# A change to a kernel

A Trainium2 kernel in Tile for eight cores. Each change is traced through the code before it is run; then its result is given, and at the end why.

## The inputs

From the reference program:

~~~python
D_MODEL = 1024
BATCH = 1
SEQ = 512
DEPTH = 2
DEC_BATCH = 1
DEC_SEQ = 512
PAST_LEN = 128
N_MIXERS = 2
N_A_LAYERS = (DEPTH + 1) // 2
N_B_LAYERS = DEPTH // 2
HEAD_DIM = 64
DILATION_PAIRS = ((128, 1), (512, 4), (2048, 16))
N_GROUPS_A = len(DILATION_PAIRS)
HEADS_PER_GROUP = 4
N_HEADS_A = N_GROUPS_A * HEADS_PER_GROUP
ATTN_WIDTH = N_HEADS_A * HEAD_DIM
CHUNK = 128
GATE_WIDTH = D_MODEL
N_SPATIAL_GROUPS = 8
SPATIAL_GROUP_WIDTH = GATE_WIDTH // N_SPATIAL_GROUPS
D_FF = 2816
CONV_WIDTH = 3
EPS = 1e-6
NEG_INF = -1e30
kernel_name = 'hybrid_dilated_attn_chunk_gmlp_encoder'
_drawn_inputs = setup_float32
def setup_float32(seed: int = 0) -> dict:
    key = jax.random.key(0)
    ks = jax.random.split(key, 18)
    f32 = jnp.float32
    def nrm(k, shape, scale):
        return jax.random.normal(k, shape, f32) * scale
    def gain(k, shape):
        return 1.0 + 0.02 * jax.random.normal(k, shape, f32)
    return {
        'x_prompt': nrm(ks[0], (BATCH, SEQ, D_MODEL), 1.0),
        'x_sample': nrm(ks[1], (DEC_BATCH, DEC_SEQ, D_MODEL), 1.0),
        'attn_norm_g': gain(ks[2], (N_A_LAYERS, D_MODEL)),
        'attn_w_qkv': nrm(ks[3], (N_A_LAYERS, D_MODEL, 3 * ATTN_WIDTH), D_MODEL ** -0.5),
        'attn_q_norm_g': gain(ks[4], (N_A_LAYERS, HEAD_DIM)),
        'attn_k_norm_g': gain(ks[5], (N_A_LAYERS, HEAD_DIM)),
        'attn_w_o': nrm(ks[6], (N_A_LAYERS, ATTN_WIDTH, D_MODEL), ATTN_WIDTH ** -0.5),
        'gmlp_norm_g': gain(ks[7], (N_B_LAYERS, D_MODEL)),
        'gmlp_w_in': nrm(ks[8], (N_B_LAYERS, D_MODEL, 2 * GATE_WIDTH), D_MODEL ** -0.5),
        'gmlp_v_norm_g': gain(ks[9], (N_B_LAYERS, GATE_WIDTH)),
        'gmlp_w_spatial': nrm(ks[10], (N_B_LAYERS, N_SPATIAL_GROUPS, CHUNK, CHUNK), CHUNK ** -0.5),
        'gmlp_b_spatial': gain(ks[11], (N_B_LAYERS, N_SPATIAL_GROUPS, CHUNK)),
        'gmlp_w_out': nrm(ks[12], (N_B_LAYERS, GATE_WIDTH, D_MODEL), GATE_WIDTH ** -0.5),
        'ffn_norm_g': gain(ks[13], (DEPTH, D_MODEL)),
        'ffn_w_up': nrm(ks[14], (DEPTH, D_MODEL, 2 * D_FF), D_MODEL ** -0.5),
        'ffn_conv_w': nrm(ks[15], (DEPTH, CONV_WIDTH, 2 * D_FF), CONV_WIDTH ** -0.5),
        'ffn_conv_b': nrm(ks[16], (DEPTH, 2 * D_FF), 0.02),
        'ffn_w_down': nrm(ks[17], (DEPTH, D_FF, D_MODEL), D_FF ** -0.5),
    }
def setup_float32(seed=0):
    import zlib
    import numpy as np
    out = dict(_drawn_inputs(seed))
    spreads = {}
    factors = {'attn_norm_g': 8.0,
     'attn_q_norm_g': 8.0,
     'attn_k_norm_g': 8.0,
     'gmlp_norm_g': 3.43,
     'gmlp_v_norm_g': 24.827,
     'gmlp_b_spatial': 24.855,
     'ffn_conv_b': 11.968,
     'ffn_norm_g': 8.0}
    for name, (base, spread) in spreads.items():
        noise = np.random.default_rng([zlib.crc32(name.encode()), seed]).standard_normal(out[name].shape)
        drawn = base * np.exp(spread * noise) if base else spread * noise
        out[name] = __import__('jax').numpy.asarray(drawn.astype(out[name].dtype))
    for name, factor in factors.items():
        out[name] = (out[name] * factor).astype(out[name].dtype)
    return out
def setup_inputs():
    return {k: jnp.asarray(v).astype(jnp.bfloat16) for k, v in setup_float32(0).items()}
~~~

## The kernel

This version passes the check below. Parts that the changes do not touch are left out, as marked.

~~~python
import ml_dtypes
import numpy as np
from concourse import bass, mybir
from concourse.kernels.custom_comms.operand import DstId, remote_transfer
from concourse.libnrt import (
    TRN2_NUM_CORES_PER_NODE as NODE,
    PhysicalAddress,
    get_dma_mask_from_physical,
    logical_to_physical_core_id,
)
BF = mybir.dt.bfloat16
F32 = mybir.dt.float32
F16 = mybir.dt.float16
OP = mybir.AluOpType
AF = mybir.ActivationFunctionType
ENG = mybir.EngineType
AX = mybir.AxisListType
EPS = 1e-6
PHYS = [[logical_to_physical_core_id(lg, nid, trn_type="TRN2") for lg in range(NODE)] for nid in range(2)]
def input_shard_spec():
    return {"ffn_w_down": (None, "hbm", None)}
def _tables():
# ... lines 23 to 33 left out
    for i in range(4):
        for g in range(3):
            sl[i, :, g] = slopes[g * 4 + i]
    ident = np.eye(128, dtype=np.float32)
    cst = np.concatenate([ident, nd], axis=1).astype(ml_dtypes.bfloat16)
    return cst, sl
def kernel(tc, ins, outs):
    nc = tc.nc
    PE, ACT, DVE, POOL, SP = nc.tensor, nc.scalar, nc.vector, nc.gpsimd, nc.sync
    cst_np, sl_np = _tables()
    cst_d = nc.inline_tensor(cst_np, name="cst_tab")
    sl_d = nc.inline_tensor(sl_np, name="slope_tab")
    pid = SP.partition_id()
    hh = pid & 1
    head = pid & 3
    pid_g = POOL.partition_id()
    bq_g = (pid_g >> 1) & 1
    from contextlib import ExitStack
    with ExitStack() as es:
        sb = es.enter_context(tc.sbuf_pool(name="sb", bufs=1))
        psx = es.enter_context(ExitStack())
        ps_ = [psx.enter_context(tc.psum_pool(name="ps", bufs=1))]
        p1n = [3]
        def T(shape, dt=BF, name=None, bufs=None, pool=None, tag=None):
            kw = {}
            if bufs is not None:
                kw["bufs"] = bufs
            if tag is not None:
                kw["tag"] = tag
            return (pool or sb).tile(list(shape), dt, name=name, **kw)
        def P1(shape, dt=F32, name="p1"):
            return ps_[0].tile(list(shape), dt, name=name, tag="b1", bufs=p1n[0])
        def warm(n):
            pt = ps_[0].tile([128, 4, 128], F32, name="pwm", tag="wm", bufs=1)
            for _ in range(n):
                PE.matmul(pt[:], ones32[:], ones32[:].unsqueeze(1).to_broadcast([128, 4, 128]), start=True, stop=True)
        def P2(shape, dt=F32, name="p2"):
            return ps_[0].tile(list(shape), dt, name=name, tag="b2", bufs=2)
# ... lines 72 to 79 left out
        cst = T([128, 10 * 128], name="cst")
        ident = cst[:, 0:128]
        nd = cst[:, 128:]
        ident16 = T([128, 128], F16, name="ident16")
        ones32 = T([128, 128], name="ones32")
        ones1 = T([128, 1], name="ones1")
        mhalf = T([128, 24], F32, name="mhalf")
        wsT = T([128, 4, 128], name="wsT")
        gv = T([128, 512], name="gv")
        gcol = T([128, 4, 8], F32, name="gcol")
        qkcol = T([128, 2], F32, name="qkcol")
        bscol = T([128, 4], F32, name="bscol")
# ... lines 92 to 94 left out
        NS = 24
        cc = es.enter_context(
            tc.collective(
                replica_groups=[list(range(8))],
# ... lines 99 to 104 left out
        def arms(engines=(ENG.Pool,)):
            for arm in tc.SwitchCoreId(list(engines), n=2 * NODE):
                phys = PHYS[arm.node_id_4 & 1]
                lg = arm.logical
                yield arm, lg % 8, lg - lg % 8, phys
        def xfer(arm, phys, base, dst_rank, src, dst, sem, engines=None):
            pd = phys[base + dst_rank]
            pa = PhysicalAddress.from_phys(pd)
            m = get_dma_mask_from_physical(arm.pa.phys, pd)
            if engines is not None:
                m &= engines
            return remote_transfer(
# ... lines 117 to 119 left out
                src=src,
                dst=dst,
            )
        def send_pair(dst, src):
            sem = free_sems.pop(0)
            for arm, r, base, phys in arms():
                cc.remote_dma_fused([xfer(arm, phys, base, r ^ 1, src, dst, sem)])
            return sem
        order = tc.manual_schedule(engines={ENG.PE, ENG.Activation, ENG.DVE, ENG.Pool, ENG.SP})
        es.enter_context(order)
        ap_ = ExitStack()
        at = ap_.enter_context(tc.sbuf_pool(name="at", bufs=1))
        lp = [at]
        xn = T([128, 4, 1024], name="xn", pool=at)
        wqk = T([128, 8, 6, 64], name="wqk", pool=at)
        wvr = T([128, 8, 3, 64], name="wvr", pool=at)
        wgq = T([128, 8, 384], F16, name="wgq", pool=at)
        wgv = T([128, 8, 192], F16, name="wgv", pool=at)
        wo = T([128, 2, 3, 1024], name="wo", pool=at)
        xT = T([128, 8, 512], name="xT", pool=at)
        xown = T([128, 8, 256], name="xown", pool=at)
        grow = T([8, 4, 128], name="grow", pool=at)
        qkrow = T([2, 64], name="qkrow", pool=at)
        ACT.dma_start(out=cst[:, 0:128], in_=cst_d[:, 0:128])
        def load_x(bs):
            with tc.If(pid < 4) as cnd:
                for b in bs:
                    SP.dma_start(out=xn[:, b], in_=ins["x_prompt"][0].rearrange("(p b) d -> p b d", b=4)[:, b])
            with cnd.Else():
                for b in bs:
                    SP.dma_start(out=xn[:, b], in_=ins["x_sample"][0].rearrange("(p b) d -> p b d", b=4)[:, b])
        wq_v = ins["attn_w_qkv"][0].rearrange("(k p) (s i d) -> p k s i d", p=128, i=4, d=64)
        load_x((0, 1))
        slope = T([128, 3], F32, name="slope", pool=at)
        SP.dma_start(out=slope[:], in_=sl_d[bass.ds(head, 1)][0])
        for k in range(4):
            SP.dma_start(out=wqk[:, k], in_=wq_v[:, k, 0:6, bass.ds(head, 1), :])
        load_x((2,))
        ACT.dma_start(out=grow[:, 0], in_=ins["attn_norm_g"][0].rearrange("(k p) -> k p", p=128))
        for j, nm in enumerate(("attn_q_norm_g", "attn_k_norm_g")):
            ACT.dma_start(out=qkrow[j : j + 1, :], in_=ins[nm][0:1, :])
        ACT.dma_start(out=grow[:, 1], in_=ins["gmlp_norm_g"][0].rearrange("(k p) -> k p", p=128))
        ACT.dma_start(out=grow[:, 2:4], in_=ins["ffn_norm_g"].rearrange("l (k p) -> k l p", p=128))
        for k in range(4, 8):
            SP.dma_start(out=wqk[:, k], in_=wq_v[:, k, 0:6, bass.ds(head, 1), :])
        load_x((3,))
        for g in range(3):
            SP.dma_start(out=wvr[:, :, g], in_=wq_v[:, :, 6 + g, bass.ds(head, 1), :].rearrange("p k i d -> p k (i d)"))
        SP.dma_start(out=cst[:, 128:], in_=cst_d[:, 128:])
        bsrow = T([4, 128], name="bsrow", pool=at)
        SP.dma_start(out=bsrow[:], in_=ins["gmlp_b_spatial"][0][bass.ds(hh * 4, 4), :])
        crow = [T([11, 4, 2, 128], name=f"crow{l}", pool=at) for l in range(2)]
        for l in range(2):
            for t in range(3):
                cv = ins["ffn_conv_w"][l, t].rearrange("(s e m c) -> m s e c", s=2, e=2, m=11)
                SP.dma_start(out=crow[l][:, t], in_=cv[:, :, bass.ds(hh, 1), :])
            cv = ins["ffn_conv_b"][l].rearrange("(s e m c) -> m s e c", s=2, e=2, m=11)
            SP.dma_start(out=crow[l][:, 3], in_=cv[:, :, bass.ds(hh, 1), :])
        wo_v = ins["attn_w_o"][0].rearrange("(g j r) d -> r j g d", g=3, j=2)
        for j in range(2):
            for g in range(3):
                SP.dma_start(out=wo[:, j, g], in_=wo_v[:, j, g])
        GROUPS = [(0, 2), (2, 2), (4, 2), (6, 2), (8, 2), (10, 1)]
        def load_up_group(l, gi, gate=None):
            v = ins["ffn_w_up"][l].rearrange("(k p) (s f) -> p k s f", p=128, s=2)
            m0, n = GROUPS[gi]
            pairt = []
            for s in range(2):
                w = T([128, 8, n * 128], name=f"wup{l}_{m0}_{s}", tag="wup", bufs=12)
                if gate is not None:
                    gate.memset(w[:, 0:8:4, 0:1], 0.0)
                for k0 in (0, 4):
                    SP.dma_start(out=w[:, k0 : k0 + 4], in_=v[:, k0 : k0 + 4, s, bass.ds(hh * 1408 + m0 * 128, n * 128)])
                pairt.append(w)
            return pairt
        wup0 = [load_up_group(0, 0), load_up_group(0, 1)]
        DVE.memset(ones32[:], 32.0)
        DVE.memset(ones1[:], 1.0)
        DVE.memset(mhalf[:], -0.5)
        for l in range(2):
            POOL.memset(halo[l][:], 0.0)
        dummy = T([128, 1], name="dummy")
        DVE.memset(dummy[:], 0.0)
        ACT.activation(dummy[:], dummy[:], AF.Exp)
        warm(12)
        ssx = T([128, 4], F32, name="ssx", pool=at)
        qn = [T([128, 6, 64], F16, name=f"qn{b}", pool=at) for b in range(4)]
        vn_ = [T([128, 192], name=f"v{b}", pool=at) for b in range(4)]
        qkT = T([64, 2, 3, 4, 128], F16, name="qkT", pool=at)
        s6s = [T([128, 6], F32, name=f"s6{b}", pool=at) for b in range(4)]
        pws = [T([128, 6], F32, name=f"pws{b}", pool=at) for b in range(4)]
        ee = T([128, 4], F32, name="ee", pool=at)
        vx = T([128, 4], F32, name="vx", pool=at)
        vpw = T([128, 4], F32, name="vpw", pool=at)
        xTv = xT[:].rearrange("p k (u b) -> p k b u", b=4)
        def x_transpose(b):
            for hf in range(2):
                pt = (P2 if hf or b == 3 else P1)([128, 4, 128], BF, name=f"pxT{b}{hf}")
                for k in range(4):
                    PE.transpose(pt[:, k], xn[:, b, (4 * hf + k) * 128 : (4 * hf + k + 1) * 128], ident)
                if hf == 0:
                    DVE.tensor_copy(xTv[:, 0:4, b], pt[:])
                else:
                    ACT.copy(xTv[:, 4:8, b], pt[:])
        def x_square(b):
            jk = xown[:, 4 * (b // 2) : 4 * (b // 2) + 4].rearrange("p a t -> p (a t)")
            ACT.activation(jk, xn[:, b], AF.Square, accum_out=ssx[:, b : b + 1])
        def col_transpose(dst, row, n):
            pt = P1([128, 8], BF, name="pcol")
            cols = row.shape[1]
            PE.transpose(pt[:cols, :n], row, ident[:n, :n])
            DVE.tensor_copy(dst, pt[:cols, :n])
        def gain_consts():
            pt = P1([128, 4, 8], BF, name="pcolg")
            for j in range(1, 4):
                PE.transpose(pt[:, j], grow[:, j], ident[:8, :8])
            DVE.tensor_copy(gcol[:, 1:4], pt[:, 1:4])
        pq = [None] * 4
        def qk_mm(bs, mid=None, mk=4):
            for b in bs:
                pq[b] = P1([128, 6, 64], name=f"pqk{b}") if b < 3 else ps_[0].tile([128, 6, 64], F32, name="pqk3", tag="wm", bufs=1)
            for k in range(8):
                for b in bs:
                    PE.matmul(pq[b][:].rearrange("p a d -> p (a d)"), xTv[:, k, b], wgq[:, k], start=(k == 0), stop=(k == 7))
                if k == mk and mid is not None:
                    mid()
        sqt_ = [None] * 4
        def qk_sq(b):
            sqt_[b] = T([128, 6, 64], F32, name=f"sqq{b}", pool=at, tag="sqq", bufs=2)
            ACT.activation(sqt_[b][:], pq[b][:], AF.Square)
        def qk_stat(b):
            DVE.tensor_scalar(ee[:, b : b + 1], ssx[:, b : b + 1], 64 * EPS / 1024, 64 * EPS * EPS, op0=OP.mult, op1=OP.add)
            DVE.tensor_reduce(s6s[b][:], sqt_[b][:], AX.X, OP.add)
            DVE.tensor_scalar(s6s[b][:], s6s[b][:], ee[:, b : b + 1], None, op0=OP.add)
        def qk_pow(b, t=None):
            c = slice(0, 6) if t is None else slice(3 * t, 3 * t + 3)
            POOL.tensor_tensor(pws[b][:, c], s6s[b][:, c], mhalf[:, c], op=OP.pow)
        qraw = [None] * 4
        qr_t = T([128, 4, 3, 64], F32, name="qr_t", tag="x13")
        def q_raw(b):
            qraw[b] = qr_t[:, b - 1]
            ACT.copy(qraw[b], pq[b][:, 0:3])
        def qk_norm(b, t=None):
            c = slice(0, 6) if t is None else slice(3 * t, 3 * t + 3)
            n = c.stop - c.start
            src = qraw[b] if t == 0 and qraw[b] is not None else pq[b][:, c]
            DVE.tensor_tensor(qn[b][:, c], src, pws[b][:, c].unsqueeze(2).to_broadcast([128, n, 64]), op=OP.mult)
        pvv = [None, None]
        def v_mm(b):
            if b % 2 == 0:
                pvv[b // 2] = P1([128, 2, 192], name=f"pvv{b}") if b == 0 else ps_[0].tile([128, 2, 192], F32, name="pvv2", tag="wm", bufs=1)
            for k in range(8):
                PE.matmul(pvv[b // 2][:, b % 2], xTv[:, k, b], wgv[:, k], start=(k == 0), stop=(k == 7))
        def qk_t(b, t):
            pt = (P1, P2)[t]([64, 3, 128], F16, name=f"pqkT{b}{t}")
            for a in range(3):
                PE.transpose(pt[:, a], qn[b][:, 3 * t + a], ident16[:])
            if t == 0 and b == 2:
                ACT.activation(qkT[:, 0, :, b], pt[:], AF.Copy, scale=qkcol[0:64, 0:1])
            elif t == 0:
                DVE.tensor_scalar(qkT[:, 0, :, b], pt[:], qkcol[0:64, 0:1], None, op0=OP.mult)
            else:
                ACT.copy(qkT[:, 1, :, b], pt[:])
        stage = [T([64, 2, 3, 128], name=f"stage{c}", pool=at) for c in range(2)]
        Pr, Zs, Dz, PTs, Ss = [None] * 4, [None] * 4, [None] * 4, [None] * 4, [None] * 4
        def s_parts(b):
            S = Ss[b]
            return [
                (S[:, 0:512], qkT[:, 0, 0, b], qkT[:, 1, 0].rearrange("p a c -> p (a c)"), nd[:, (3 - b) * 128 : (7 - b) * 128]),
                (S[:, 512:640], qkT[:, 0, 1, b], qkT[:, 1, 1, b], nd[:, 7 * 128 : 8 * 128]),
                (S[:, 640:768], qkT[:, 0, 2, b], qkT[:, 1, 2, b], nd[:, 8 * 128 : 9 * 128]),
            ]
        def bias(b):
            Ss[b] = P2([128, 768], name=f"S{b}")
            for g, (o, q, k, n) in enumerate(s_parts(b)):
                PE.matmul(o, dhi[:, g], n, start=(g < 2), stop=False)
        def scores(b):
            for g, (o, q, k, n) in enumerate(s_parts(b)):
                PE.matmul(o, q, k, start=False, stop=(g != 1))
        def smax(b):
            S = Ss[b]
            nm = T([128, 1], F32, name=f"nm{b}", pool=at)
            Zs[b] = T([128, 1], F32, name=f"zs{b}", pool=at)
            DVE.tensor_reduce(nm[:], S[:], AX.X, OP.max, negate=True)
            Pr[b] = T([128, 768], name=f"pr{b}", pool=at, tag="pr", bufs=2)
            ACT.activation(Pr[b][:], S[:], AF.Exp, bias=nm[:], scale=1.0, accum_out=Zs[b][:])
        def inv_z(b):
            rz = T([128, 1], F32, name=f"rz{b}", pool=at)
            DVE.reciprocal(rz[:], Zs[b][:])
            Dz[b] = T([128, 128], F16, name=f"dz{b}", pool=at, tag="dz", bufs=2)
            DVE.tensor_scalar(Dz[b][:], ident16[:], rz[:], 32.0, op0=OP.mult, op1=OP.mult)
        def ptr(b):
            pt = [P1([128, 3, 128], name=f"pPT{b}_{e}") for e in range(2)]
            PTs[b] = T([128, 6, 128], name=f"PT{b}", pool=at, tag="PT", bufs=2)
            for j in range(6):
                PE.matmul(pt[j // 3][:, j % 3], Pr[b][:, j * 128 : (j + 1) * 128], Dz[b][:], start=True, stop=True)
            ACT.copy(PTs[b][:, 0:3], pt[0][:])
            DVE.tensor_copy(PTs[b][:, 3:6], pt[1][:])
        def pv(b):
            po = P1([64, 3, 128], name=f"po{b}")
            for j in range(4):
                PE.matmul(po[:, 0], vn_[j][:, 0:64], PTs[b][:, j], start=(j == 0), stop=(j == 3))
            PE.matmul(po[:, 1], vn_[b][:, 64:128], PTs[b][:, 4], start=True, stop=True)
            PE.matmul(po[:, 2], vn_[b][:, 128:192], PTs[b][:, 5], start=True, stop=True)
            o = stage[b // 2][:].rearrange("d h g (u v) -> d v g h u", v=2)[:, b & 1]
            if b == 2:
                ACT.copy(o, po[:].rearrange("d g (h u) -> d g h u", h=2))
            else:
                DVE.tensor_copy(o, po[:].rearrange("d g (h u) -> d g h u", h=2))
        def send_o(c):
# ... lines 330 to 336 left out
                            arm, phys, base, (r & 4) + j,
                            stage[c][:, j >> 1],
                            oT[(i % 2) * 64 : (i % 2) * 64 + 64, i // 2, c],
                            sem,
                            engines=0x1111 << j,
                        )
                    )
                cc.remote_dma_fused(ts)
            return sem
        x_transpose(0)
        DVE.tensor_copy(ident16[:], ident)
        col_transpose(gcol[:, 0], grow[:, 0], 8)
        x_transpose(1)
        col_transpose(qkcol[0:64, :], qkrow[:], 2)
        DVE.tensor_scalar(qkcol[0:64, 0:1], qkcol[0:64, 0:1], qkcol[0:64, 1:2], 8.0, op0=OP.mult, op1=OP.mult)
        gain_consts()
        x_square(0)
        x_square(1)
        x_square(2)
        def wgq_scale(k0, k1):
            for k in range(k0, k1):
                DVE.tensor_scalar(wgq[:, k], wqk[:, k].rearrange("p a d -> p (a d)"), gcol[:, 0, k : k + 1], None, op0=OP.mult)
        def wgv_scale(k0, k1, eng=DVE):
            for k in range(k0, k1):
                eng.tensor_scalar(wgv[:, k], wvr[:, k].rearrange("p a d -> p (a d)"), gcol[:, 0, k : k + 1], None, op0=OP.mult)
        dhi = T([128, 3, 128], F16, name="dhi", pool=at)
        for g in range(3):
            POOL.tensor_scalar(dhi[:, g], ident, slope[:, g : g + 1], None, op0=OP.mult)
        wgq_scale(0, 8)
        qk_mm((0, 1), lambda: x_transpose(2))
        qk_sq(0)
        qk_sq(1)
        qk_stat(0)
        qk_pow(0)
        qk_mm((2,), lambda: x_transpose(3), 1)
        qk_stat(1)
        qk_pow(1, 1)
        wgv_scale(0, 8)
        qk_sq(2)
        x_square(3)
        qk_stat(2)
        qk_pow(2, 1)
        qk_norm(0)
        qk_mm((3,))
        qk_sq(3)
        qk_stat(3)
        qk_pow(3, 1)
        q_raw(1)
        q_raw(2)
        qk_t(0, 1)
        qk_norm(1, 1)
        v_mm(0)
        DVE.tensor_scalar(vx[:], ssx[:], 1024 * EPS, None, op0=OP.add)
        qk_pow(1, 0)
        POOL.tensor_tensor(vpw[:], vx[:], mhalf[:, 0:4], op=OP.pow)
        qk_norm(2, 1)
        qk_t(0, 0)
        qk_t(1, 1)
        qk_t(2, 1)
        qk_norm(3, 1)
        qk_t(3, 1)
        q_raw(3)
        bias(0)
        qk_pow(2, 0)
        qk_pow(3, 0)
        for h in range(2):
            for q in range(2):
                POOL.tensor_copy(xown[:, 4 * q : 4 * q + 4, h * 128 : h * 128 + 128], xT[:, 4 * q : 4 * q + 4, bass.ds(bq_g * 256 + h * 128, 128)])
        pw_ = {}
        x1T = T([128, 8, 256], name="x1T", tag="x13")
        xo_v = xown[:].rearrange("p k (u c v) -> p k c u v", c=2, v=2)
        def w_o(c, dh, pool=None):
            pt = P1([128, 4, 128], name=f"pwo{c}{dh}")
            pw_[c, dh] = pt
            for e in range(4):
                d = 4 * dh + e
                for j in range(2):
                    for g in range(3):
                        PE.matmul(
                            pt[:, e], wo[:, j, g, d * 128 : (d + 1) * 128], oT[:, j, c, g],
                            start=(j == 0 and g == 0), stop=False,
                        )
                PE.matmul(pt[:, e].rearrange("p (u v) -> p u v", v=2), ident, xo_v[:, d, c], start=False, stop=True)
        def cat(t, c):
            return t.rearrange("p (u c v) -> p c u v", c=2, v=2)[:, c]
        def x1_out(c, dh, F):
            pt = pw_[c, dh]
            xg = F.xg
            if dh == 1:
                x1c = xn[:, 2 + c, 0:512].rearrange("p (k t) -> p k t", k=4)
            sq = F.sq_half(c, dh)
            ds_ = slice(4 * dh, 4 * dh + 4)
            o = x1T[:, ds_].rearrange("p d (u c v) -> p c d u v", c=2, v=2)[:, c]
            if dh == 0:
                src = pt
                ACT.activation(sq, pt[:], AF.Square)
            else:
                src = x1c
                DVE.tensor_copy(x1c, pt[:])
                DVE.tensor_tensor(sq, x1c, x1c, op=OP.mult)
            for e in range(4):
                d = 4 * dh + e
                i = src[:, e].rearrange("p (u v) -> p u v", v=2)
                dst = cat(xg[:, d, 1:257], c)
                if dh == 0:
                    ACT.activation(dst, i, AF.Copy, scale=gcol[:, 2, d : d + 1])
                else:
                    DVE.tensor_scalar(dst, i, gcol[:, 2, d : d + 1], None, op0=OP.mult)
            if dh == 0:
                ACT.copy(o, pt[:].rearrange("p d (u v) -> p d u v", v=2))
            else:
                POOL.tensor_copy(o, x1c.rearrange("p d (u v) -> p d u v", v=2))
        NR = 4
        class Ffn:
            def __init__(self, l, xg, hT, gT, X, wup):
                self.l, self.xg, self.hT, self.gT, self.X, self.wup = l, xg, hT, gT, X, wup
                self.raw, self.yr, self.sqt, self.pn = {}, {}, [None, None], None
            def w_of(self, m, s):
                gi = m // 2
                return self.wup[gi][s], m - GROUPS[gi][0]
            def raw_mm(self, m, cols, new):
                for s in range(2):
                    if new:
                        self.raw[m, s] = P1([128, 256], name=f"pr{self.l}_{m}_{s}")
                    w, mi = self.w_of(m, s)
                    for k in range(8):
                        PE.matmul(
                            cols(self.raw[m, s][:]), w[:, k, mi * 128 : (mi + 1) * 128], cols(self.xg[:, k, 1:257]),
                            start=(k == 0), stop=(k == 7),
                        )
            def raw_save(self, m):
                for s in range(2):
                    y = T([128, 258], name=f"yr{self.l}_{m}_{s}", pool=lp[0], tag=f"yr{m}{s}", bufs=1)
                    POOL.memset(y[:, 0:258:257], 0.0)
                    ACT.copy(y[:, 1:257], self.raw[m, s][:])
                    self.yr[m, s] = y
            def sq_half(self, c, dh):
                if dh == 0:
                    self.sqt[c] = xn[:, c].rearrange("p (k t) -> p k t", k=8)
                return self.sqt[c][:, 4 * dh : 4 * dh + 4]
            def sq(self, c):
                X = self.X[:, :, c * 128 : (c + 1) * 128]
                self.sqt[c] = T([128, 8, 128], name=f"sqf{self.l}{c}", pool=lp[0], tag=f"sq{c}", bufs=1)
                DVE.tensor_tensor(self.sqt[c][:], X, X, op=OP.mult)
            def pss(self, c):
                if self.pn is None:
                    self.pn = P1([128, 2], name=f"pn{self.l}")
                for k in range(8):
                    PE.matmul(self.pn[:, c : c + 1], self.sqt[c][:, k], ones1[:], start=(k == 0), stop=(k == 7))
            def rstd(self):
                l = self.l
                sse = T([128, 2], F32, name=f"sse{l}", pool=lp[0])
                DVE.tensor_scalar(sse[:], self.pn[:], 1024 * EPS, None, op0=OP.add)
                pw = T([128, 2], F32, name=f"pwf{l}", pool=lp[0])
                POOL.tensor_tensor(pw[:], sse[:], mhalf[:, 0:2], op=OP.pow)
                self.dg = T([128, 2, 128], name=f"dgf{l}", pool=lp[0])
                for c in range(2):
                    DVE.tensor_scalar(self.dg[:, c], ident, pw[:, c : c + 1], None, op0=OP.mult)
# ... lines 495 to 514 left out
            def scale_raw(self, m):
                for s in range(2):
                    y = self.yr[m, s]
                    DVE.tensor_tensor(y[:, 1:257], y[:, 1:257], Rt[self.l][:], op=OP.mult)
            def halo_in(self):
                cc.wait_inc(self.sem, 16, acquire=[halo[self.l][:]])
            def h_scale(self):
                l = self.l
                for q in range(2):
                    ks = slice(4 * q, 4 * q + 4)
                    DVE.tensor_tensor(
                        self.hT[:, ks, 1:257], self.xg[:, ks, 1:257],
                        Rt[l][:].unsqueeze(1).to_broadcast([128, 4, 256]), op=OP.mult,
                    )
            def h_edge(self):
                DVE.tensor_copy(self.hT[:, :, 0:258:257].rearrange("p k s -> p s k"), halo[self.l][:])
# ... lines 531 to 542 left out
            def conv_raw(self, m):
                self.conv(m, [self.yr[m, s][:] for s in range(2)], True)
            def edge_fix(self, m):
                acc = self.racc[m]
                for s in range(2):
                    DVE.tensor_tensor(acc[s][:, 0:256:255], acc[s][:, 0:256:255], self.yh[:, :, m, s], op=OP.add)
            def full(self, m):
                pts = []
                for s in range(2):
                    pt = P1([128, 258], name=f"pu{self.l}_{m}_{s}")
                    pts.append(pt[:])
                    w, mi = self.w_of(m, s)
                    for k in range(8):
                        PE.matmul(pt[:], w[:, k, mi * 128 : (mi + 1) * 128], self.hT[:, k], start=(k == 0), stop=(k == 7))
                self.conv(m, pts)
            racc = {}
            def conv(self, m, pts, raw=False):
                l = self.l
                cw = lambda t, s: ccol[l][:, t, s, m : m + 1]
# ... lines 562 to 587 left out
            def silu(self):
                if self.pend is None:
                    return
                m, acc = self.pend
                self.pend = None
                sg = T([128, 256], name=f"sg_{self.l}_{m}", pool=lp[0], tag="sg", bufs=2)
                ACT.activation(sg[:], acc[0][:], AF.Silu)
                (DVE if m == 10 else POOL).tensor_tensor(self.gT[:, m], sg[:], acc[1][:], op=OP.mult)
            def run(self, cb, gate, between=None):
                full = lambda t: t
                self.raw_mm(0, cb, False)
                self.raw_save(0)
                self.pss(1)
                self.rstd()
                self.raw_mm(1, cb, False)
                self.raw_save(1)
                self.bcast(gate)
                self.scale_raw(0)
                self.h_scale()
                self.raw_mm(2, full, True)
                self.conv_raw(0)
                self.scale_raw(1)
                self.raw_save(2)
                self.raw_mm(3, full, True)
                self.halo_in()
                self.h_edge()
# ... lines 614 to 629 left out
                for m in range(5, 11):
                    self.full(m)
                    if m == 6 and between is not None:
                        between()
                self.silu()
            def silu_raw(self, m):
                pend, self.pend = self.pend, (m, self.racc[m])
                self.silu()
                self.pend = pend
        def partial_out(psum, dh, xprev, rcv, snd, t, c):
            ds_ = slice(4 * dh, 4 * dh + 4)
            ACT.copy(snd[:, ds_], psum[:])
            DVE.tensor_tensor(t[:, ds_], psum[:], xprev[:, ds_, c * 128 : (c + 1) * 128], op=OP.add)
            return send_pair(rcv[:, ds_], snd[:, ds_])
        h0T = T([128, 8, 258], name="h0T", tag="hT")
        xg0 = T([128, 8, 258], name="xg0", tag="xg")
        gT0 = T([128, 11, 256], name="gT0", tag="gT")
        F0 = Ffn(0, xg0, h0T, gT0, x1T, wup0)
        def v_out(c):
            for b in (2 * c, 2 * c + 1):
                ACT.activation(vn_[b][:], pvv[c][:, b % 2], AF.Copy, scale=vpw[:, b : b + 1])
        def conv_consts():
            pt = P1([128, 2, 8, 16], BF, name="pcc")
            for l in range(2):
                for t in range(4):
                    for s in range(2):
                        PE.transpose(pt[:, l, t * 2 + s, 0:11], crow[l][:, t, s], ident[:11, :11])
            for l in range(2):
                DVE.tensor_copy(ccol[l][:].rearrange("p t s m -> p (t s) m"), pt[:, l, :, 0:11])
        qk_norm(1, 0)
        scores(0)
        smax(0)
        qk_t(1, 0)
        v_mm(1)
        bias(1)
        v_out(0)
        scores(1)
        qk_norm(2, 0)
        smax(1)
        v_mm(2)
        qk_t(2, 0)
        inv_z(0)
        qk_norm(3, 0)
        inv_z(1)
        qk_t(3, 0)
        ptr(0)
        bias(2)
        scores(2)
        smax(2)
        v_mm(3)
        v_out(1)
        ptr(1)
        bias(3)
        scores(3)
        inv_z(2)
        smax(3)
        warm(1)
        pv(0)
        pv(1)
        semA = send_o(0)
        inv_z(3)
        ptr(2)
        warm(1)
        ptr(3)
        pv(2)
        warm(1)
        pv(3)
        semB = send_o(1)
        ACT.activation(dummy[:], dummy[:], AF.Silu)
        cc.wait_inc(semA, 16, acquire=[oT[:, :, 0]])
        w_o(0, 0)
        x1_out(0, 0, F0)
        w_o(0, 1)
        x1_out(0, 1, F0)
        psx.close()
        ps_[0] = es.enter_context(tc.psum_pool(name="ps8", bufs=1, reuse_waits="tile"))
        p1n[0] = 7
        ca = lambda t: cat(t, 0)
        cb = lambda t: cat(t, 1)
        cc.wait_inc(semB, 16, acquire=[oT[:, :, 1]])
        w_o(1, 0)
        x1_out(1, 0, F0)
        w_o(1, 1)
        x1_out(1, 1, F0)
        F0.pss(0)
        F0.raw_mm(0, ca, True)
        conv_consts()
        col_transpose(bscol[:], bsrow[:], 4)
        F0.raw_mm(1, ca, True)
        wup0.append(load_up_group(0, 2, DVE))
        ap_.close()
        lp[0] = es.enter_context(tc.sbuf_pool(name="late", bufs=1, reuse_waits="tile"))
        win = T([128, 8, 2, 512], name="win", pool=lp[0])
        wout = T([128, 4, 1024], name="wout", pool=lp[0])
# ... lines 724 to 726 left out
        def gate0():
            SP.dma_start(out=wsn[:], in_=ins["gmlp_w_spatial"][0].rearrange("g p q -> p g q")[:, bass.ds(hh * 4, 4), :])
            SP.dma_start(out=gvr[:], in_=ins["gmlp_v_norm_g"][0:1, bass.ds(hh * 512, 512)].to_broadcast([128, 512]))
            for gi in range(3, 6):
                wup0.append(load_up_group(0, gi, DVE if gi == 3 else None))
            dv = ins["ffn_w_down"][0].rearrange("(m p) d -> p m d", p=128)
            for m in range(0, 11, 2):
                SP.dma_start(out=wdn0[:, m : min(11, m + 2)], in_=dv[:, m : min(11, m + 2)])
            win_v = ins["gmlp_w_in"][0].rearrange("(k p) (s f) -> p k s f", p=128, s=2)
            for s in (1, 0):
                for k0 in range(0, 8, 2):
                    SP.dma_start(out=win[:, k0 : k0 + 2, s], in_=win_v[:, k0 : k0 + 2, s, bass.ds(hh * 512, 512)])
        def spatial_consts():
            pt = P1([128, 4, 128], BF, name="pws")
            for g in range(4):
                PE.transpose(pt[:, g], wsn[:, g], ident)
            DVE.tensor_copy(wsT[:], pt[:])
            DVE.tensor_scalar(gv[:], gvr[:], 32.0, None, op0=OP.mult)
        F0.run(cb, gate0, spatial_consts)
        ACT.activation(dummy[:], dummy[:], AF.Gelu_apprx_tanh)
        tt = [T([128, 8, 128], name=f"tt{c}", pool=lp[0]) for c in range(2)]
        snd = [T([128, 8, 128], name=f"snd{c}", pool=lp[0]) for c in range(2)]
# ... lines 749 to 755 left out
        def resid_in(c, t, rcv, sems_, Xn, xg, gidx):
            for q in range(2):
                ks = slice(4 * q, 4 * q + 4)
                cc.wait_inc(sems_[q], 16, acquire=[rcv[:, ks]])
                DVE.tensor_tensor(Xn[:, ks, c * 128 : (c + 1) * 128], t[:, ks], rcv[:, ks], op=OP.add)
                for k in range(4 * q, 4 * q + 4):
                    src = Xn[:, k, c * 128 : (c + 1) * 128]
                    if k % 2 == 0:
                        ACT.activation(xg[:, k], src, AF.Copy, scale=gcol[:, gidx, k : k + 1])
                    else:
                        DVE.tensor_scalar(xg[:, k], src, gcol[:, gidx, k : k + 1], None, op0=OP.mult)
        def g_in(c):
            resid_in(c, tt[c], rcv0[c], sem0[c], x2T, xgm[c], 1)
            sqg[c] = T([128, 8, 128], name=f"sqg{c}", pool=lp[0], tag=f"sq{c}", bufs=1)
            X = x2T[:, :, c * 128 : (c + 1) * 128]
            DVE.tensor_tensor(sqg[c][:], X, X, op=OP.mult)
# ... lines 772 to 806 left out
        def g_u(c):
            pu_ = P1([128, 512], name=f"pgu{c}")
            for k in range(8):
                PE.matmul(pu_[:], xgm[c][:, k], win[:, k, 0], start=(k == 0), stop=(k == 7))
            ACT.activation(ut[c][:], pu_[:], AF.Gelu_apprx_tanh, scale=scg[c][:])
        def v_stat(c):
            DVE.tensor_tensor_reduce(vg[c][:], vt[c][:], vt[c][:], 1.0, 0.0, OP.mult, OP.add, ssv[c][:])
            sem = send_pair(rcvv[c][:], ssv[c][:])
            DVE.tensor_tensor(vg[c][:], vt[c][:], gv[:], op=OP.mult)
            return sem
        def v_norm(c, sem):
            cc.wait_inc(sem, 16, acquire=[rcvv[c][:]])
            st = T([128, 1], F32, name=f"st{c}", pool=lp[0])
            DVE.tensor_scalar(st[:], ssv[c][:], rcvv[c][:], 1024 * EPS, op0=OP.add, op1=OP.add)
            rv = T([128, 1], F32, name=f"rv{c}", pool=lp[0])
            POOL.tensor_tensor(rv[:], st[:], mhalf[:, 0:1], op=OP.pow)
            vq = vt[c]
            DVE.tensor_scalar(vq[:], vg[c][:], rv[:], None, op0=OP.mult)
            return vq
        def g_spatial(c, vq):
            pS = P1([128, 4, 128], name=f"pS{c}")
            y = T([128, 4, 128], name=f"y{c}", pool=lp[0], tag="y", bufs=2)
            for g in range(4):
                PE.matmul(pS[:, g], wsT[:, g], vq[:, g * 128 : (g + 1) * 128], start=True, stop=True)
            for g in range(4):
                DVE.scalar_tensor_tensor(y[:, g], pS[:, g], bscol[:, g : g + 1], ut[c][:, g * 128 : (g + 1) * 128], op0=OP.add, op1=OP.mult)
            return y
        def g_yt(c, y):
            yT = T([128, 4, 128], name=f"yT{c}", pool=lp[0], tag="yT", bufs=2)
            for hf in range(2):
                pt = P1([128, 2, 128], BF, name=f"pyT{c}{hf}")
                for g in range(2):
                    PE.transpose(pt[:, g], y[:, 2 * hf + g], ident)
                o = yT[:, 2 * hf : 2 * hf + 2]
                if hf == 0:
                    ACT.copy(o, pt[:])
                else:
                    DVE.tensor_copy(o, pt[:])
            return yT
        semg = [[None, None], [None, None]]
        tg = [T([128, 8, 128], name=f"tg{c}", pool=lp[0]) for c in range(2)]
        def g_out(c, yT, dhs=(0, 1)):
            for dh in dhs:
                po = P1([128, 4, 128], name=f"pgo{c}{dh}")
                for d in range(4 * dh, 4 * dh + 4):
                    for g in range(4):
                        PE.matmul(po[:, d - 4 * dh], wout[:, g, d * 128 : (d + 1) * 128], yT[:, g], start=(g == 0), stop=(g == 3))
                semg[c][dh] = partial_out(po, dh, x2T, rcvg[c], snd[c], tg[c], c)
# ... lines 855 to 895 left out
        def gate1():
            wup1.append(load_up_group(1, 5, DVE))
            dv = ins["ffn_w_down"][1].rearrange("(m p) d -> p m d", p=128)
            for half, off in ((1, (1 - hh) * 512), (0, hh * 512)):
                for m0 in range(0, 11, 3):
                    m1 = min(11, m0 + 3)
                    SP.dma_start(out=wdn1[:, m0:m1, half * 512 : half * 512 + 512], in_=dv[:, m0:m1, bass.ds(off, 512)])
# ... lines 903 to 908 left out
        def other_half(c):
            cs = slice(c * 128, (c + 1) * 128)
            po = P1([128, 512], name=f"pfo{c}")
            for m in range(11):
                PE.matmul(po[:], gT1[:, m, cs], wdn1[:, m, 512:1024], start=(m == 0), stop=(m == 10))
            sf = snd[c][:, 0:4].rearrange("p d t -> p (d t)")
            ACT.copy(sf, po[:])
            semf[c] = send_pair(rcvf[c][:], sf)
# ... lines 917 to 932 left out
        def n_inc(phys, base):
            to = phys[base]
            return sum(bin(get_dma_mask_from_physical(phys[base + j], to)).count("1") for j in range(1, 8))
        def store(c, f0, f1, sem):
            for arm, r, base, phys in arms((ENG.Pool, ENG.SP)):
                if r == 0:
                    cc.wait_inc(sem, n_inc(phys, base), acquire=[finR[:, c, :, f0:f1]])
                    for a in range(2):
                        o = outs[a][0].rearrange("(b c p) (e f) -> c p b e f", b=2, c=2, e=2)[c][:, :, :, f0:f1]
                        i = finR[:, c, a * 4 : a * 4 + 4, f0:f1].rearrange("p (b e) f -> p b e f", b=2)
                        if f1 - f0 == 512:
                            SP.dma_start(out=o, in_=i)
                        else:
                            for e in range(2):
                                SP.dma_start(out=o[:, :, e], in_=i[:, :, e])
# ... lines 948 to 956 left out
~~~

## The check

Each version is built for the chip and then run in the instruction-level simulator with its race detector on. The run must end, and the outputs must be finite and agree with the reference within bounds. A version can fail by a data race, a semaphore race, a deadlock, NaN or inf, wrong values, a read of memory that it has not written, or a refusal by the build. The simulator fills memory that was never written with NaN and refuses most reads of bytes that still belong to an earlier tile. Tile gives a tile its slot at its first write; tiles of one tag take their slots in the order in which the code first writes them, while other ready work may be reordered; a deadlock over slots is found when the kernel is built.

## Change 1, to the kernel above

~~~diff
--- before.py
+++ after.py
@@ -47,13 +47,13 @@
     hh = pid & 1
     head = pid & 3
     pid_g = POOL.partition_id()
-    bq_g = (pid_g >> 1) & 1
+    bq = (pid >> 1) & 1
     from contextlib import ExitStack
     with ExitStack() as es:
         sb = es.enter_context(tc.sbuf_pool(name="sb", bufs=1))
         psx = es.enter_context(ExitStack())
         ps_ = [psx.enter_context(tc.psum_pool(name="ps", bufs=1))]
-        p1n = [3]
+        p1n = [2]
         def T(shape, dt=BF, name=None, bufs=None, pool=None, tag=None):
             kw = {}
             if bufs is not None:
@@ -133,11 +133,9 @@
         xn = T([128, 4, 1024], name="xn", pool=at)
         wqk = T([128, 8, 6, 64], name="wqk", pool=at)
         wvr = T([128, 8, 3, 64], name="wvr", pool=at)
-        wgq = T([128, 8, 384], F16, name="wgq", pool=at)
-        wgv = T([128, 8, 192], F16, name="wgv", pool=at)
         wo = T([128, 2, 3, 1024], name="wo", pool=at)
-        xT = T([128, 8, 512], name="xT", pool=at)
-        xown = T([128, 8, 256], name="xown", pool=at)
+        xT = T([128, 4, 8, 128], F16, name="xT", pool=at)
+        xo = T([128, 2, 1024], name="xo", pool=at)
         grow = T([8, 4, 128], name="grow", pool=at)
         qkrow = T([2, 64], name="qkrow", pool=at)
         ACT.dma_start(out=cst[:, 0:128], in_=cst_d[:, 0:128])
@@ -175,6 +173,14 @@
                 SP.dma_start(out=crow[l][:, t], in_=cv[:, :, bass.ds(hh, 1), :])
             cv = ins["ffn_conv_b"][l].rearrange("(s e m c) -> m s e c", s=2, e=2, m=11)
             SP.dma_start(out=crow[l][:, 3], in_=cv[:, :, bass.ds(hh, 1), :])
+        def load_own(x):
+            for c in range(2):
+                v = x[0].rearrange("(h u c v) d -> h c u v d", h=2, c=2, v=2)
+                SP.dma_start(out=xo[:, c], in_=v[bass.ds(bq, 1), c][0])
+        with tc.If(pid < 4) as cnd:
+            load_own(ins["x_prompt"])
+        with cnd.Else():
+            load_own(ins["x_sample"])
         wo_v = ins["attn_w_o"][0].rearrange("(g j r) d -> r j g d", g=3, j=2)
         for j in range(2):
             for g in range(3):
@@ -201,6 +207,10 @@
         dummy = T([128, 1], name="dummy")
         DVE.memset(dummy[:], 0.0)
         ACT.activation(dummy[:], dummy[:], AF.Exp)
+        pcol0 = P1([128, 8], BF, name="pcol0")
+        pvv = [ps_[0].tile([128, 2, 192], F32, name="pvv0", tag="v", bufs=1), None]
+        pq = [None] * 4
+        pq[0] = ps_[0].tile([128, 6, 64], F32, name="pqk0", tag="q", bufs=4)
         warm(12)
         ssx = T([128, 4], F32, name="ssx", pool=at)
         qn = [T([128, 6, 64], F16, name=f"qn{b}", pool=at) for b in range(4)]
@@ -211,21 +221,22 @@
         ee = T([128, 4], F32, name="ee", pool=at)
         vx = T([128, 4], F32, name="vx", pool=at)
         vpw = T([128, 4], F32, name="vpw", pool=at)
-        xTv = xT[:].rearrange("p k (u b) -> p k b u", b=4)
-        def x_transpose(b):
+        def x_transpose(b, acth):
             for hf in range(2):
-                pt = (P2 if hf or b == 3 else P1)([128, 4, 128], BF, name=f"pxT{b}{hf}")
+                pt = P1([128, 4, 128], BF, name=f"pxT{b}{hf}")
+                ks = slice(4 * hf, 4 * hf + 4)
                 for k in range(4):
                     PE.transpose(pt[:, k], xn[:, b, (4 * hf + k) * 128 : (4 * hf + k + 1) * 128], ident)
-                if hf == 0:
-                    DVE.tensor_copy(xTv[:, 0:4, b], pt[:])
+                if hf == 0 or not acth:
+                    DVE.tensor_tensor(xT[:, b, ks], pt[:], gcol[:, 0, ks].unsqueeze(2).to_broadcast([128, 4, 128]), op=OP.mult)
                 else:
-                    ACT.copy(xTv[:, 4:8, b], pt[:])
+                    for k in range(4):
+                        ACT.activation(xT[:, b, 4 + k], pt[:, k], AF.Copy, scale=gcol[:, 0, 4 + k : 5 + k])
         def x_square(b):
-            jk = xown[:, 4 * (b // 2) : 4 * (b // 2) + 4].rearrange("p a t -> p (a t)")
+            jk = wo[:, b // 2, b % 2]
             ACT.activation(jk, xn[:, b], AF.Square, accum_out=ssx[:, b : b + 1])
-        def col_transpose(dst, row, n):
-            pt = P1([128, 8], BF, name="pcol")
+        def col_transpose(dst, row, n, pt=None):
+            pt = pt or P1([128, 8], BF, name="pcol")
             cols = row.shape[1]
             PE.transpose(pt[:cols, :n], row, ident[:n, :n])
             DVE.tensor_copy(dst, pt[:cols, :n])
@@ -234,13 +245,13 @@
             for j in range(1, 4):
                 PE.transpose(pt[:, j], grow[:, j], ident[:8, :8])
             DVE.tensor_copy(gcol[:, 1:4], pt[:, 1:4])
-        pq = [None] * 4
         def qk_mm(bs, mid=None, mk=4):
             for b in bs:
-                pq[b] = P1([128, 6, 64], name=f"pqk{b}") if b < 3 else ps_[0].tile([128, 6, 64], F32, name="pqk3", tag="wm", bufs=1)
+                if pq[b] is None:
+                    pq[b] = ps_[0].tile([128, 6, 64], F32, name=f"pqk{b}", tag="q", bufs=4)
             for k in range(8):
                 for b in bs:
-                    PE.matmul(pq[b][:].rearrange("p a d -> p (a d)"), xTv[:, k, b], wgq[:, k], start=(k == 0), stop=(k == 7))
+                    PE.matmul(pq[b][:].rearrange("p a d -> p (a d)"), xT[:, b, k], wqk[:, k].rearrange("p a d -> p (a d)"), start=(k == 0), stop=(k == 7))
                 if k == mk and mid is not None:
                     mid()
         sqt_ = [None] * 4
@@ -264,14 +275,13 @@
             n = c.stop - c.start
             src = qraw[b] if t == 0 and qraw[b] is not None else pq[b][:, c]
             DVE.tensor_tensor(qn[b][:, c], src, pws[b][:, c].unsqueeze(2).to_broadcast([128, n, 64]), op=OP.mult)
-        pvv = [None, None]
         def v_mm(b):
-            if b % 2 == 0:
-                pvv[b // 2] = P1([128, 2, 192], name=f"pvv{b}") if b == 0 else ps_[0].tile([128, 2, 192], F32, name="pvv2", tag="wm", bufs=1)
+            if b == 2:
+                pvv[1] = ps_[0].tile([128, 2, 192], F32, name="pvv2", tag="wm", bufs=1)
             for k in range(8):
-                PE.matmul(pvv[b // 2][:, b % 2], xTv[:, k, b], wgv[:, k], start=(k == 0), stop=(k == 7))
-        def qk_t(b, t):
-            pt = (P1, P2)[t]([64, 3, 128], F16, name=f"pqkT{b}{t}")
+                PE.matmul(pvv[b // 2][:, b % 2], xT[:, b, k], wvr[:, k].rearrange("p a d -> p (a d)"), start=(k == 0), stop=(k == 7))
+        def qk_t(b, t, pt=None):
+            pt = pt or P1([64, 3, 128], F16, name=f"pqkT{b}{t}")
             for a in range(3):
                 PE.transpose(pt[:, a], qn[b][:, 3 * t + a], ident16[:])
             if t == 0 and b == 2:
@@ -343,35 +353,28 @@
                     )
                 cc.remote_dma_fused(ts)
             return sem
-        x_transpose(0)
+        col_transpose(gcol[:, 0], grow[:, 0], 8, pcol0)
+        x_transpose(0, True)
         DVE.tensor_copy(ident16[:], ident)
-        col_transpose(gcol[:, 0], grow[:, 0], 8)
-        x_transpose(1)
+        x_transpose(1, True)
         col_transpose(qkcol[0:64, :], qkrow[:], 2)
         DVE.tensor_scalar(qkcol[0:64, 0:1], qkcol[0:64, 0:1], qkcol[0:64, 1:2], 8.0, op0=OP.mult, op1=OP.mult)
         gain_consts()
         x_square(0)
         x_square(1)
-        x_square(2)
-        def wgq_scale(k0, k1):
-            for k in range(k0, k1):
-                DVE.tensor_scalar(wgq[:, k], wqk[:, k].rearrange("p a d -> p (a d)"), gcol[:, 0, k : k + 1], None, op0=OP.mult)
-        def wgv_scale(k0, k1, eng=DVE):
-            for k in range(k0, k1):
-                eng.tensor_scalar(wgv[:, k], wvr[:, k].rearrange("p a d -> p (a d)"), gcol[:, 0, k : k + 1], None, op0=OP.mult)
         dhi = T([128, 3, 128], F16, name="dhi", pool=at)
         for g in range(3):
             POOL.tensor_scalar(dhi[:, g], ident, slope[:, g : g + 1], None, op0=OP.mult)
-        wgq_scale(0, 8)
-        qk_mm((0, 1), lambda: x_transpose(2))
+        qk_mm((0, 1), lambda: x_transpose(2, False))
         qk_sq(0)
         qk_sq(1)
+        x_square(2)
         qk_stat(0)
         qk_pow(0)
-        qk_mm((2,), lambda: x_transpose(3), 1)
+        qk_mm((2,), lambda: x_transpose(3, True), 2)
+        v_mm(0)
         qk_stat(1)
         qk_pow(1, 1)
-        wgv_scale(0, 8)
         qk_sq(2)
         x_square(3)
         qk_stat(2)
@@ -383,28 +386,31 @@
         qk_pow(3, 1)
         q_raw(1)
         q_raw(2)
+        qk_norm(1, 1)
+        v_mm(1)
         qk_t(0, 1)
-        qk_norm(1, 1)
-        v_mm(0)
         DVE.tensor_scalar(vx[:], ssx[:], 1024 * EPS, None, op0=OP.add)
         qk_pow(1, 0)
         POOL.tensor_tensor(vpw[:], vx[:], mhalf[:, 0:4], op=OP.pow)
         qk_norm(2, 1)
+        v_mm(2)
         qk_t(0, 0)
         qk_t(1, 1)
         qk_t(2, 1)
         qk_norm(3, 1)
         qk_t(3, 1)
+        v_mm(3)
         q_raw(3)
+        psx.close()
+        psx2 = es.enter_context(ExitStack())
+        ps_[0] = psx2.enter_context(tc.psum_pool(name="psb", bufs=1, reuse_waits="tile"))
+        p1n[0] = 3
+        pt10 = P1([64, 3, 128], F16, name="pqkT10")
         bias(0)
         qk_pow(2, 0)
         qk_pow(3, 0)
-        for h in range(2):
-            for q in range(2):
-                POOL.tensor_copy(xown[:, 4 * q : 4 * q + 4, h * 128 : h * 128 + 128], xT[:, 4 * q : 4 * q + 4, bass.ds(bq_g * 256 + h * 128, 128)])
         pw_ = {}
         x1T = T([128, 8, 256], name="x1T", tag="x13")
-        xo_v = xown[:].rearrange("p k (u c v) -> p k c u v", c=2, v=2)
         def w_o(c, dh, pool=None):
             pt = P1([128, 4, 128], name=f"pwo{c}{dh}")
             pw_[c, dh] = pt
@@ -416,7 +422,7 @@
                             pt[:, e], wo[:, j, g, d * 128 : (d + 1) * 128], oT[:, j, c, g],
                             start=(j == 0 and g == 0), stop=False,
                         )
-                PE.matmul(pt[:, e].rearrange("p (u v) -> p u v", v=2), ident, xo_v[:, d, c], start=False, stop=True)
+                PE.matmul(pt[:, e], xo[:, c, d * 128 : (d + 1) * 128], ident, start=False, stop=True)
         def cat(t, c):
             return t.rearrange("p (u c v) -> p c u v", c=2, v=2)[:, c]
         def x1_out(c, dh, F):
@@ -659,25 +665,22 @@
         qk_norm(1, 0)
         scores(0)
         smax(0)
-        qk_t(1, 0)
-        v_mm(1)
+        qk_t(1, 0, pt10)
         bias(1)
         v_out(0)
         scores(1)
         qk_norm(2, 0)
         smax(1)
-        v_mm(2)
         qk_t(2, 0)
+        v_out(1)
         inv_z(0)
         qk_norm(3, 0)
         inv_z(1)
-        qk_t(3, 0)
-        ptr(0)
         bias(2)
         scores(2)
+        ptr(0)
+        qk_t(3, 0)
         smax(2)
-        v_mm(3)
-        v_out(1)
         ptr(1)
         bias(3)
         scores(3)
@@ -701,7 +704,7 @@
         x1_out(0, 0, F0)
         w_o(0, 1)
         x1_out(0, 1, F0)
-        psx.close()
+        psx2.close()
         ps_[0] = es.enter_context(tc.psum_pool(name="ps8", bufs=1, reuse_waits="tile"))
         p1n[0] = 7
         ca = lambda t: cat(t, 0)
~~~

### Trace

1. Hunks in order.
 - `bq_g` on Pool becomes `bq = (pid >> 1) & 1` on SP; `p1n` goes 3 to 2.
 - `wgq`, `wgv`, `xown` go; `xT` becomes F16 `[128,4,8,128]`; `xo [128,2,1024]` is new.
 - `load_own` adds SP DMAs into `xo` inside an If/Else on `pid`.
 - `pcol0` (tag b1), `pvv0` (tag v, 1 buf) and `pqk0` (tag q, 4 bufs) are created before `warm(12)`.
 - `x_transpose` applies `gcol[:, 0]` while evacuating PSUM; `x_square` takes `wo[:, b // 2, b % 2]` as its scratch; `col_transpose` and `qk_t` accept a given tile.
 - `qk_mm` and `v_mm` use raw `wqk` and `wvr`; `pq` moves to tag q, `pvv[0]` to tag v.
 - The scaling passes go; the calls of `v_mm`, `qk_t`, `x_square` and `ptr` are reordered.
 - `psx` closes after `q_raw(3)`; pool `psb` opens with b1 at 3; `pt10` is created; the Pool copies into `xown` go.
 - `w_o` adds the residual by `xo` times `ident`; the later close becomes `psx2.close()`.

2. Bank count. Pool `ps` now holds b1 2, v 1, q 4, wm 1, which is 8; P2 is no longer called before its close. Pool `psb` holds b1 3, b2 2 tiles of 768 fp32 = 3072 B = 2 banks each, so 4, and wm 1: 8 again. Both fit exactly.

3. Does the two-slot b1 chain stall? First writes run pcol0 (slot 0), pxT00 (1), pxT01 (0), pxT10 (1), pxT11 (0), pcol (1), pcolg (0), then pxT20 and pxT21 inside `qk_mm`. Each is drained by DVE or ACT with inputs available earlier. `gcol[:, 0]` is written by `col_transpose(gcol[:, 0], grow[:, 0], 8, pcol0)` before the first evacuation reads it, so the moved read has its writer.

4. Operands of the new evacuation: `DVE.tensor_tensor(xT[:, b, ks], pt[:], gcol[:, 0, ks].unsqueeze(2)...)` has one PSUM input and one SBUF input. The Trainium skill's PSUM page allows VectorE at most one tensor input from PSUM, which is met. The ACT form carries a `[128,1]` scale, as other activations here do. The matmul pairs F16 with BF; the old one paired BF `xT` with F16 `wgq`, so the same two 2-byte dtypes meet with their roles swapped.

5. Arithmetic of QKV: formerly x times (g·W), now (x·g) times W, with g per contraction row in both. `xT[:, b, k]` holds the tokens 4p+b that `xTv[:, k, b]` held. The values agree up to rounding, and x·8 sits well inside fp16.

6. `pvv[0]` and `pvv[1]` are read by `v_out` after `psx.close()`. Can a `psb` tile take their banks too early? The read after a close has a counterpart in `F0.pss(1)`, which reads `xn[:, 1]` after `ap_.close()`; in both places the successor pool has `reuse_waits="tile"`. If tags are laid out in creation order, b1 covers banks 0–2, q's 3–6 become b2, and wm stays at 7. PE then writes S0 on 3–4, pt10 on 0, S1 on 5–6, pqkT20 on 1, and pPT0_0 on 2, the old `pvv[0]`. ACT's order is `smax(0)`, `v_out(0)`, `smax(1)`, the `qkT` copy for b=2, `v_out(1)`; none of these needs `ptr(0)`. `warm(1)` on 7 comes after `v_out(1)` as well. Under that layout no cycle forms; the layout rule itself is not printed.

7. The old q banks: `qk_norm(0)`, the three `q_raw` calls and `qk_norm(1..3, 1)` all precede `bias(0)` in the code, so S0 and S1 can take those banks without waiting on anything that depends on them.

8. Residual: `rearrange("(h u c v) d -> h c u v d", h=2, c=2, v=2)` gives u = 64. Row h = bq, slice c, partition 2u+v is token 256·bq+4u+2c+v. The old path took `xT` tokens from `bq_g * 256` and viewed them `(u c v)`, the same tokens. `xo[:, c, d-block]` transposed against `ident` gives [128 features, 128 tokens] in (u v) order, which `pt[:, e]` expects. The DMA source is `[64,2,1024]` against `[128,1024]`: the element counts match (131072), but whether the builder accepts the differing dims is not shown. This is a residual risk of a refusal.

9. Scratch in `wo`: who writes those bytes last before `w_o` reads them? The loads `SP.dma_start(out=wo[:, j, g], in_=wo_v[:, j, g])` stay directly after `load_own`, before `wup0`, and no hunk removes or repeats them. The calls `x_square(0)`, `x_square(1)`, `x_square(2)`, `x_square(3)` come much later, after `x_transpose(1, True)` and beyond. By hand:
 - b=0 writes squares of x to `wo[:, 0, 0]`;
 - b=1 to `wo[:, 0, 1]`;
 - b=2 to `wo[:, 1, 0]`;
 - b=3 to `wo[:, 1, 1]`.
 Each is 1024 bf16 per partition, one whole (j, g) plane.

10. Could the dependency tracking put the DMA after the square? The accesses are recorded in code order: DMA write, ACT write, PE read. The write-after-write edge makes the ACTIVATE wait for the DMA, so the square lands on top. It is therefore not a race; the junk always wins. Formerly the scratch was `xown`, which Pool refilled by `tensor_copy` after the squares. Nothing refills `wo`.

11. Follow it to the output. `w_o` multiplies `wo[:, j, g, d * 128 : ...]` by `oT` for j in 0..1, g in 0..2. Planes (0,0), (0,1), (1,0), (1,1) hold x² (mean near 1), and only g=2 holds weights of scale 768^-0.5 ≈ 0.036. The attention contribution to x1 is thus wrong by more than an order of magnitude on every core. The entries are finite, x² reaching some 20 to 30, and sums over 4·128 rows stay far inside fp32 and bf16 range, so no overflow is visible in the printed lines.

12. Stall check for the new ACT write: `x_square(0)` waits for wo's DMA. That DMA sits behind loads on SP that need no result of ACT's later work. This costs time but forms no cycle.

13. Weighing: step 9 is certain on every schedule, and its effect is large and finite. The possible refusal of the `xo` DMA (step 8) and the bank layout (step 6) are only possibilities. The forecast is that the kernel builds, runs to its end and returns values that miss the reference, because four of the six planes of `attn_w_o` are overwritten by squares of x.

Verdict before the run: it gives wrong values (chance of passing: 4 in 100).

### Result

The version deadlocked.

~~~text
concourse.bass_interp.DeadlockException: Deadlock detected!
Core 0, ins I-465, BassTilePoolBoundary (release boundary of pool ps) from kernel.py::404 deadlocked waiting for instruction I-497, InstActivation from kernel.py::656 to complete in instruction I-465
Core 0, ins I-465, BassTilePoolBoundary (release boundary of pool ps) from kernel.py::404 deadlocked waiting for instruction I-498, InstActivation from kernel.py::656 to complete in instruction I-465
Core 0, ins I-465, BassTilePoolBoundary (release boundary of pool ps) from kernel.py::404 deadlocked waiting for instruction I-7859, BassTileRelease from test.py::544 to start in instruction I-465
Core 0, ins I-465, BassTilePoolBoundary (release boundary of pool ps) from kernel.py::404 deadlocked waiting for instruction I-7905, BassTileRelease from test.py::544 to start in instruction I-465
Core 0, ins I-466, BassTilePoolBoundary (alloc boundary of pool psb) from kernel.py::406 deadlocked waiting for instruction I-465, BassTilePoolBoundary (release boundary of pool ps) from kernel.py::404 to start in instruction I-466
Core 0, ins I-471, InstMatmult from kernel.py::305 deadlocked waiting for instruction I-466, BassTilePoolBoundary (alloc boundary of pool psb) from kernel.py::406 to complete in instruction I-471
Core 0, ins I-472, InstMatmult from concourse/k
~~~

## Trying a fix

The message is cut. The release boundary of `ps` (I-465, line 404) waits for I-497 and I-498, the ACTIVATEs of `v_out` (line 656). Boundary I-466 of `psb` waits for I-465, and matmul I-471 of `bias(0)` (line 305) waits for I-466. On ACT `smax(0)` precedes `v_out(0)` and reads S0, which needs `bias(0)`: a ring. The early `psx.close()` set it off, since `pvv[0]` and `pvv[1]` are still unread; `reuse_waits="tile"` does not remove the boundary. Both reads must precede the close, where `vpw` and all four `v_mm` are already issued. Extending `ps` instead would undo the bank split. Separately, trace step 9 holds: the squares overwrite loaded `wo` planes, so they need their own scratch.

~~~diff
--- before.py
+++ after.py
@@ -233,7 +233,7 @@
                     for k in range(4):
                         ACT.activation(xT[:, b, 4 + k], pt[:, k], AF.Copy, scale=gcol[:, 0, 4 + k : 5 + k])
+        sqj = T([128, 1024], name="sqj", pool=at)
         def x_square(b):
-            jk = wo[:, b // 2, b % 2]
-            ACT.activation(jk, xn[:, b], AF.Square, accum_out=ssx[:, b : b + 1])
+            ACT.activation(sqj[:], xn[:, b], AF.Square, accum_out=ssx[:, b : b + 1])
         def col_transpose(dst, row, n, pt=None):
             pt = pt or P1([128, 8], BF, name="pcol")
@@ -402,4 +402,6 @@
         v_mm(3)
         q_raw(3)
+        for b in range(4):
+            ACT.activation(vn_[b][:], pvv[b // 2][:, b % 2], AF.Copy, scale=vpw[:, b : b + 1])
         psx.close()
         psx2 = es.enter_context(ExitStack())
@@ -652,7 +654,4 @@
         gT0 = T([128, 11, 256], name="gT0", tag="gT")
         F0 = Ffn(0, xg0, h0T, gT0, x1T, wup0)
-        def v_out(c):
-            for b in (2 * c, 2 * c + 1):
-                ACT.activation(vn_[b][:], pvv[c][:, b % 2], AF.Copy, scale=vpw[:, b : b + 1])
         def conv_consts():
             pt = P1([128, 2, 8, 16], BF, name="pcc")
@@ -668,10 +667,8 @@
         qk_t(1, 0, pt10)
         bias(1)
-        v_out(0)
         scores(1)
         qk_norm(2, 0)
         smax(1)
         qk_t(2, 0)
-        v_out(1)
         inv_z(0)
         qk_norm(3, 0)
~~~

All printed reads of `ps` tiles now precede its close, and the moved ACTIVATEs need only `v_mm` and `vpw`, neither of which touches `psb`, so the ring is gone. The scratch adds 2048 bytes per partition, while the change freed 9216 net. `wo` keeps its weights. What remains is a fault that the deadlock hid, such as the row order delivered by the `xo` DMA; the hand count agrees there, so a pass is likely. Chance of passing: 82 in 100.

The patched version passed the check.

The pass confirms that the ring is gone once the reads stand before `psx.close()`; no run tested the `sqj` hunk alone, and the patched version was not run on a chip. The patch cures the fault and keeps the bank split, giving up the place of `v_out` among the `psb` work and 2048 bytes per partition for the scratch. "Both reads must precede the close" is too strong: directly after it, before `bias(0)`, nothing ahead of them on ACT would need `psb`.

## Why change 1 failed

The deciding rule comes from the message: the alloc boundary of `psb` waits for the one release boundary of all of `ps`, although `psb` has `reuse_waits="tile"`. Before the change `psx.close()` stood after `x1_out(0, 1, F0)`, behind both calls of `v_out` and every score tile, so no boundary lay between `bias(0)` and `v_out(0)`. The other half of the ring, from `smax(0)` to `v_out(0)` on ACT, is read from the code, since the message is cut before it.

The second fault, read from the code, is that a tile loaded once keeps its weights only if nothing writes it between the load and its last read; `xown` could serve as scratch because Pool refilled it afterwards.

On a chip. The build stops while the instructions are being ordered, so no program exists and nothing reaches a chip.

The trace in hindsight. Step 6 met the place and closed it wrongly. It wrote down ACT's order, "`smax(0)`, `v_out(0)`, `smax(1)`", yet assumed that each `psb` tile waits only for its own banks, on a layout it admitted was not printed. Step 7 fails with it: S0 did wait for `v_out`, through the boundary. Step 13 inherits the error where it ranks step 6 as only a possibility and forecasts that the kernel runs to its end.

The precedent was misread. `F0.pss(1)` also reads `xn[:, 1]` after `ap_.close()`, but what likely protects it, since part of the code between is left out, is that nothing ahead of it on PE needs the `late` pool. Before `v_out(0)` stands `smax(0)`, which does need `psb`. Asking that of both calls would have shown the risk of a ring before the run.

The fault of steps 9 to 11 follows from the code, but its wrong values were never run: the first run stopped on the deadlock, and the patched version has its own scratch. The refusal feared in step 8 did not come: the patched version leaves the `xo` load as it was and passes.

To carry over. When a change closes a pool and opens its successor earlier, list every access to the old pool's tiles that the code still makes after the close. Check that neither the access nor anything ahead of it on its engine, in a fixed schedule, depends on a tile of the new pool, directly or through another engine; do not count on `reuse_waits="tile"` to limit the wait to one tile.
